# A change to a kernel

A Trainium2 kernel in raw Bass. Each change is traced through the code before it is run; then its result is given, and at the end why.

## The inputs

From the reference program:

~~~python
D_MODEL = 1024
BATCH = 1
SEQ = 512
DEPTH = 1
GRID_W = 64
N_HEADS = 16
HEAD_DIM = D_MODEL // N_HEADS
ATTN_WIDTH = N_HEADS * HEAD_DIM
WIN_ROWS = 8
WIN_COLS = 16
Q_COLS = 16
K_COLS = 32
N_CBLK = GRID_W // Q_COLS
LRU_WIDTH = D_MODEL
LRU_BLOCKS = 16
LRU_BLOCK = LRU_WIDTH // LRU_BLOCKS
LRU_C = 8.0
CONV_W = 4
CONV_LEFT = 2
D_FF = 2816
FFN_RES = 0.5
EPS = 1e-6
IN_WIDTH = 2 * LRU_WIDTH + 3 * ATTN_WIDTH + 2 * D_MODEL
DEPTH_2 = 2
HEAD_DIM_2 = 64
SC_WIDTH = 512
SC_TAPS = 3
DA_HEADS = 8
DA_WIDTH = DA_HEADS * HEAD_DIM_2
DA_PAIRS = ((128, 1), (512, 4), (2048, 16))
CC_WIDTH = 512
CC_TAPS = 31
SB_HEADS = 8
SB_WIDTH = SB_HEADS * HEAD_DIM_2
BLOCK_Q = 128
FFN_TAPS = 3
REL_BUCKETS = 32
REL_MAX_DIST = 2048
N_EVEN = (DEPTH_2 + 1) // 2
N_ODD = DEPTH_2 // 2
EVEN_IN = 3 * SC_WIDTH + 3 * DA_WIDTH
EVEN_MIX = SC_WIDTH + DA_WIDTH
ODD_IN = 2 * CC_WIDTH + 3 * SB_WIDTH
ODD_MIX = CC_WIDTH + SB_WIDTH
_drawn_inputs = setup_inputs
def setup_inputs(seed=0):
    out = dict(first_inputs(seed))
    for name, value in second_inputs(seed + 1).items():
        if name != "x":
            out[name + "_2"] = value
    return out
def setup_inputs(seed=0):
    import zlib
    import numpy as np
    out = dict(_drawn_inputs(seed))
    spreads = {}
    factors = {'norm_ffn1': 3.245,
     'norm_mix': 3.57,
     'q_norm': 8.0,
     'k_norm': 8.0,
     'rel_pos_bias': 14.614,
     'norm_ffn2': 13.157,
     'b_cc_2': 133.9,
     'ln_cc_b_2': 200.0,
     'b_ffn_conv_2': 123.933,
     'conv_b': 2.892,
     'norm_g_2': 18.804,
     'rel_bias_2': 63.088,
     'ln_cc_g_2': 64.0}
    for name, (base, spread) in spreads.items():
        noise = np.random.default_rng([zlib.crc32(name.encode()), seed]).standard_normal(out[name].shape)
        drawn = base * np.exp(spread * noise) if base else spread * noise
        out[name] = __import__('jax').numpy.asarray(drawn.astype(out[name].dtype))
    for name, factor in factors.items():
        out[name] = (out[name] * factor).astype(out[name].dtype)
    return out
~~~

## The kernel

This version passes the check below. Parts that the changes do not touch are left out, as marked.

~~~python
from collections import namedtuple
from contextlib import ExitStack
import numpy as np
import concourse.bass as bass
from concourse import mybir
P = 128
SEQ = 512
D = 1024
DT = D // P
FF = 2816
FT = FF // P
EPS = 1e-6
# ... lines 13 to 36 left out
def Names(**things):
    return namedtuple("Names", list(things))(**things)
def wait(eng, sem, value):
    if not (isinstance(value, int) and value <= 0):
        eng.wait_ge(sem, value)
def own_wait(eng, held):
    eng.sem_inc(held, 1)
class Stream:
# ... lines 45 to 47 left out
    def __init__(self, dram, bodies, per, K, early=False):
# ... lines 49 to 52 left out
        self.bank = {4: (0, 1, 2, 3), 5: (0, 1, 2, 3, 0), 6: (0, 1, 2, 3, 0, 1), 7: (0, 1, 2, 3, 0, 1, 2)}[per]
        self.n0 = Stream.units_before
        self.last, Stream.newest = Stream.newest, self
        self.early = 4 if early else 2
# ... lines 57 to 61 left out
    def before(self, kind, i, j):
        ring = self.raw if kind == "raw" else self.split
        back = next(b for b in range(1, self.per + 1) if ring[(j - b) % self.per] == ring[j])
        if isinstance(i, int) and i == 0 and j - back < 0:
            if self.last is None:
                return 0
            old = self.last
# ... lines 69 to 76 left out
def gated_recurrence_mixer(k, st, t, h1):
    bank, S, free, scratch = k.bank, k.S, k.free, k.scratch
    N = st.bodies
# ... lines 80 to 83 left out
    vT = scratch("m1", "vT", [SEQ])
# ... lines 85 to 101 left out
    v_tok = scratch("m1", "v_tok", [7, P])
# ... lines 103 to 108 left out
    M = k.sems("m1_", "evac gab_free zeroed sqk g2 g2p gth gelu qk_stat qk_rs qk_rr qkn conv gates gate_act t2_sqrt lru ix "
                      "v_tr v_ev scores biased negmax exps rden scaled p_tr p_ev pv bias_ready run_loaded gw_loaded "
                      "mask_loaded y1 gab yatt_used y_f y_hi y_ready hsum")
    PER = st.per
# ... lines 113 to 116 left out
    def load_params(sp, u):
        wait(sp, M.gates, 4 * u)
        src = t["gate_w"][u] if isinstance(u, int) else t["gate_w"][bass.ds(u, 1)].rearrange("a p g n -> p (a g) n")
        sp.dma_start(gate_w[:], src).then_inc(M.gw_loaded, 16)
        wait(sp, M.bias_ready, 8 * u)
        tab = t["rpb"]
        for r in range(ROWS):
            src = bass.AP(tensor=tab.tensor, offset=RPB_DR * RPB_W * 2 * u + (r * RPB_W + 1),
                          ap=[[1, 16], [RPB_DR * RPB_W, 2], [1, RUN]])
            sp.dma_start(run[r:P:ROWS], src).then_inc(M.run_loaded, 16)
    def sp(sp):
# ... lines 128 to 131 left out
        load_params(sp, 0)
        for j in range(5, PER):
            k.load_unit(sp, st, 0, j)
        for j in range(PER):
            k.load_unit(sp, st, 1, j)
            if j == 4:
                load_params(sp, 1)
        with sp.Fori(2, N) as u:
            for j in range(PER):
                k.load_unit(sp, st, u, j)
                if j == 4:
                    load_params(sp, u)
    def evac(act, u, j):
        act.wait_ge(S.mm_done, st.done(u, j))
        src = bank[st.bank[j]][:]
        if j == 0:
            wait(act, M.conv, 4 * u)
            act.activation(xr[:, 2:2 + SEQ], src, ACT.Copy).then_inc(M.evac, 1)
        elif j == 1:
            wait(act, M.gelu, 2 * u)
            act.activation(gr[:], src, ACT.Copy).then_inc(M.evac, 1)
        elif j in (2, 3):
            wait(act, M.qkn, 2 * u)
            act.activation(qk[:, j - 2], src, ACT.Copy).then_inc(M.evac, 1)
        elif j == 4:
            wait(act, M.v_tr, 2 * u)
            act.activation(perm(vT[:]), rows_of(src), ACT.Copy).then_inc(M.evac, 1)
# ... lines 159 to 161 left out
    def act_probs(act, p, s):
        act.wait_ge(M.negmax, 4 * p + (s + 1))
        for b in range(2):
            e = 2 * s + b
            act.activation(prob[:, s % 2, 256 * b:256 * b + 256], prob[:, s % 2, 256 * b:256 * b + 256], ACT.Exp,
                           bias=mx[:, e:e + 1], accum_out=den[:, e:e + 1]).then_inc(M.exps, 1)
    def act_probT(act, p, s):
        act.wait_ge(M.p_tr, 4 * p + (s + 1))
        wait(act, M.pv, 4 * p + (s - 1))
        act.activation(probT[:, s % 2], bank[6][:], ACT.Copy).then_inc(M.p_ev, 1)
# ... lines 172 to 184 left out
    def act(act, after):
        def body(p, units, prev, tail):
            u = p + 1
            def slot(j):
                if units and not (isinstance(u, int) and u == 0 and j < st.early):
                    k.split_hi(act, st, u, j)
                if not units and j < after.early:
                    k.split_hi(act, after, 0, j)
            slot(0)
            if tail:
                act_probT(act, p - 1, 2)
# ... lines 196 to 204 left out
            if tail:
                act_probT(act, p - 1, 3)
# ... lines 207 to 216 left out
            if tail:
                act.wait_ge(M.y_f, p)
                act.activation(k.tile_of(k.aH, p - 1), y[:], ACT.Copy).then_inc(M.y_hi, 1)
# ... lines 220 to 228 left out
            if prev:
# ... lines 230 to 235 left out
                act.activation(v_tok[:, 0:4], bank[6][:].rearrange("p (a n) -> p a n", a=4), ACT.Copy)\
                   .then_inc(M.v_ev, 1)
# ... lines 238 to 242 left out
            if prev:
                act.wait_ge(M.v_tr, 2 * p + 2)
                act.activation(v_tok[:, 4:7], bank[6][:, 0:384].rearrange("p (a n) -> p a n", a=3), ACT.Copy)\
                   .then_inc(M.v_ev, 1)
                act_probs(act, p, 0)
                act_probs(act, p, 1)
# ... lines 249 to 251 left out
            if prev:
                act_probT(act, p, 0)
                act_probs(act, p, 2)
                act_probs(act, p, 3)
                act_probT(act, p, 1)
        body(-1, True, False, False)
        body(0, True, True, False)
        with act.Fori(1, N - 1) as p:
            body(p, True, True, True)
        body(N - 1, False, True, True)
        act_probT(act, N - 1, 2)
        act_probT(act, N - 1, 3)
        act.wait_ge(M.y_f, N)
        act.activation(k.tile_of(k.aH, N - 1), y[:], ACT.Copy).then_inc(M.y_hi, 1)
    def dve_scores(dve, p, s):
        dve.wait_ge(M.scores, 4 * p + (s + 1))
        wait(dve, M.p_tr, 4 * p + (s - 1))
        if s == 0:
            dve.wait_ge(M.bias_ready, 8 * p + 8)
        hh, pr = s // 2, s % 2
        for b in range(2):
            e = 2 * s + b
            own_wait(dve, k.held_dve)
            dve.tensor_tensor_reduce(out=prob[:, s % 2, 256 * b:256 * b + 256],
                                     in0=bank[4 + s % 2][:, 256 * b:256 * b + 256], in1=bias[:, hh, 2 * pr + b],
                                     scale=1.0, scalar=-3.0e38, op0=ALU.add, op1=ALU.max,
                                     accum_out=mx[:, e:e + 1]).then_inc(M.biased, 1)
        dve.wait_ge(M.biased, 8 * p + (2 * s + 2))
        dve.tensor_scalar(mx[:, 2 * s:2 * s + 2], mx[:, 2 * s:2 * s + 2], -1.0, None, ALU.mult).then_inc(M.negmax, 1)
    def dve_scale(dve, p, s):
        dve.wait_ge(M.exps, 8 * p + (2 * s + 2))
        dve.reciprocal(den[:, 2 * s:2 * s + 2], den[:, 2 * s:2 * s + 2]).then_inc(M.rden, 1)
        dve.wait_ge(M.rden, 4 * p + (s + 1))
        pair = den[:, 2 * s:2 * s + 2]
        by = bass.AP(tensor=pair.tensor, offset=pair.offset, ap=[pair.ap[0], [1, 2], [0, 256]])
        both = prob[:, s % 2].rearrange("p (b n) -> p b n", b=2)
        dve.tensor_tensor(both, both, by, ALU.mult).then_inc(M.scaled, 1)
# ... lines 289 to 300 left out
    def dve_tail(dve, q):
        dve.wait_ge(M.pv, 4 * q + 4)
        dve.wait_ge(M.gab, 2 * q + 2)
        wait(dve, M.y_hi, q)
        wait(dve, M.y_ready, q)
# ... lines 306 to 308 left out
        dve.tensor_tensor(y[:], y[:], y1[:], ALU.add).then_inc(M.y_f, 1)
    def dve_low(dve, q):
        dve.wait_ge(M.y_hi, q + 1)
        dve.tensor_tensor(k.tile_of(k.aL, q), y[:], k.tile_of(k.aH, q).bitcast(F32), ALU.subtract)\
           .then_inc(M.y_ready, 1)
    def dve(dve, after):
        def body(p, units, prev, tail):
            u = p + 1
            def slot(j):
                if units and not (isinstance(u, int) and u == 0 and j < st.early):
                    k.split_lo(dve, st, u, j)
                if not units and j < after.early:
                    k.split_lo(dve, after, 0, j)
# ... lines 322 to 334 left out
            if tail:
                dve_tail(dve, p - 1)
            slot(3)
            if tail:
# ... lines 339 to 350 left out
            if prev:
                dve_scores(dve, p, 0)
                dve_scores(dve, p, 1)
                dve_scale(dve, p, 0)
                dve_scale(dve, p, 1)
                dve_lru(dve, p, 0)
            slot(6)
            if prev:
                dve_lru(dve, p, 1)
                dve_scores(dve, p, 2)
                dve_scale(dve, p, 2)
                dve_scores(dve, p, 3)
                dve_scale(dve, p, 3)
# ... lines 364 to 367 left out
        with dve.Fori(1, N - 1) as p:
            body(p, True, True, True)
        body(N - 1, False, True, True)
        dve_tail(dve, N - 1)
        dve_low(dve, N - 1)
    def y_ready(pe):
        return lambda f: pe.wait_ge(M.y_ready, f + 1)
    early = (0, 1, 2, 3, 4, 5)
    def pe_scores(pe, p, s):
# ... lines 377 to 382 left out
        for b in range(2):
            n = 2 * pr + b
            last = pe.matmul(bank[4 + s % 2][:, 256 * b:256 * b + 256],
# ... lines 386 to 388 left out
        last.then_inc(M.scores, 1)
    def pe_probT(pe, p, s):
        pe.wait_ge(M.scaled, 4 * p + (s + 1))
        if s == 0:
            pe.wait_ge(M.v_ev, 2 * p + 2)
        else:
            pe.wait_ge(M.p_ev, 4 * p + s)
        for n in range(4):
            last = pe.transpose(bank[6][:, P * n:P * n + P], prob[:, s % 2, P * n:P * n + P], k.ident[:])
        last.then_inc(M.p_tr, 1)
    def pe_pv(pe, p, s):
        hh, pr = s // 2, s % 2
        pe.wait_ge(M.p_ev, 4 * p + (s + 1))
        if s == 0:
            wait(pe, M.yatt_used, p)
        for b in range(2):
            n = 2 * pr + b
            off = KSTART[n] * ROWS
            for c in range(2):
                o_ = off + P * c
                vt = o_ // P if o_ % P == 0 else 4 + o_ // P
                last = pe.matmul(bank[7][64 * hh:64 * hh + 64, P * n:P * n + P], v_tok[:, vt, 64 * hh:64 * hh + 64],
                                 probT[:, s % 2, 256 * b + P * c:256 * b + P * c + P], start=c == 0, stop=c == 1)
        last.then_inc(M.pv, 1)
# ... lines 413 to 417 left out
    def pe(pe, h0, after):
        def body(p, units, prev, tail):
            u = p + 1
            def unit(j):
                if not units:
                    if 1 <= j <= after.early:
                        if j == 1:
                            pe.wait_ge(M.evac, PER * N)
                            for f in early:
                                y_ready(pe)(f)
                        k.proj_start(pe, after, j - 1, early)
# ... lines 429 to 436 left out
            unit(0)
            if tail:
                pe_pv(pe, p - 1, 2)
                pe_probT(pe, p - 1, 3)
# ... lines 441 to 445 left out
            if tail:
                pe_pv(pe, p - 1, 3)
            unit(1)
            if prev:
                for n in range(2):
                    pe.wait_ge(M.sqk, 2 * p + (n + 1))
                    if n == 0:
                        wait(pe, M.p_ev, 4 * p)
# ... lines 454 to 456 left out
            unit(2)
            if prev:
# ... lines 459 to 461 left out
                for n in range(4):
                    last = pe.transpose(bank[6][:, P * n:P * n + P], vT[:, P * n:P * n + P], k.ident[:])
                last.then_inc(M.v_tr, 1)
            unit(3)
            if prev:
                pe_scores(pe, p, 0)
                pe_scores(pe, p, 1)
                pe.wait_ge(M.v_ev, 2 * p + 1)
                for n in range(3):
                    last = pe.transpose(bank[6][:, P * n:P * n + P], vT[:, 64 + P * n:64 + P * n + P], k.ident[:])
                last.then_inc(M.v_tr, 1)
            unit(4)
            if prev:
                pe_probT(pe, p, 0)
                pe_scores(pe, p, 2)
            unit(5)
            if prev:
                pe.wait_ge(M.qk_rs, 4 * p + 2)
                pe_pv(pe, p, 0)
                pe_probT(pe, p, 1)
                pe_scores(pe, p, 3)
            unit(6)
            if prev:
                pe_pv(pe, p, 1)
                pe_probT(pe, p, 2)
# ... lines 487 to 489 left out
        with pe.Fori(1, N - 1) as p:
            body(p, True, True, True)
        body(N - 1, False, True, True)
        pe_pv(pe, N - 1, 2)
        pe_probT(pe, N - 1, 3)
        pe_pv(pe, N - 1, 3)
    def pool(pool):
        def body(p):
# ... lines 498 to 526 left out
            wait(pool, M.y_f, p)
# ... lines 528 to 536 left out
        with pool.Fori(1, N) as p:
            body(p)
    return Names(sp=sp, act=act, dve=dve, pe=pe, pool=pool, y_ready=y_ready, late=(6, 7))
def score_tile(i):
    return P * (i + 1)
def conv_attention_mixer(k, st, t, h1):
    bank, S, scratch = k.bank, k.S, k.scratch
    N, PER = st.bodies, st.per
# ... lines 545 to 550 left out
    yc = scratch("m2", "yc", [SEQ])
    y = scratch("m2", "y", [SEQ])
    qk = scratch("m2", "qk", [2, SEQ])
    vT = scratch("m2", "vT", [SEQ])
    prob = scratch("m2", "prob", [4, SEQ])
    probT = scratch("m2", "probT", [2, SEQ])
    v_tok = scratch("m2", "v_tok", [4, P])
# ... lines 558 to 563 left out
    M = k.sems("m2_", "evac cu cc yc yc_hi yc_low v_tr v_ev scores biased negmax exps rden scaled p_tr p_ev pv "
                      "bias_loaded tab_in tab_mm tab_sum tab_out y_f y_hi y_low")
    def load_params(act, u):
        wait(act, M.biased, 8 * u)
        for hh in range(2):
            src = bass.AP(tensor=t["dist_table"].tensor, offset=DIST * 2 * u + (DIST * hh + 1), ap=[[1, P], [1, SEQ]])
            act.dma_start(bias[:, hh], src).then_inc(M.bias_loaded, 16)
    def sp(sp):
# ... lines 572 to 578 left out
        with sp.Fori(1, N) as u:
            for j in range(PER):
                k.load_unit(sp, st, u, j)
    def evac(act, u, j):
        act.wait_ge(S.mm_done, st.done(u, j))
        src = bank[st.bank[j]][:]
        if j == 0:
            wait(act, M.yc, u)
            act.activation(gb[:], src, ACT.Copy).then_inc(M.evac, 1)
        elif j in (1, 2):
            wait(act, M.cu, u)
            act.activation((gc, xa)[j - 1][:], src, ACT.Copy).then_inc(M.evac, 1)
        elif j in (3, 4):
            wait(act, M.scores, 8 * u)
            act.activation(qk[:, j - 3], src, ACT.Copy, scale=0.125 if j == 3 else 1.0).then_inc(M.evac, 1)
        else:
            wait(act, M.v_tr, u)
            act.activation(vT[:], src, ACT.Copy).then_inc(M.evac, 1)
    def act_probs(act, p, s):
        w = score_tile(s % 4)
        act.wait_ge(M.negmax, 8 * p + (s + 1))
        act.activation(prob[:, s % 4, 0:w], prob[:, s % 4, 0:w], ACT.Exp, bias=mx[:, s:s + 1],
                       accum_out=den[:, s:s + 1]).then_inc(M.exps, 1)
    def act_probT(act, p, s):
        w = score_tile(s % 4)
        act.wait_ge(M.p_tr, 8 * p + (s + 1))
# ... lines 605 to 672 stand in the diff
        dve.wait_ge(M.scores, 8 * p + (s + 1))
        wait(dve, M.p_tr, 8 * p + (s - 3))
        if s == 0:
            dve.wait_ge(M.bias_loaded, 32 * p + 32)
        own_wait(dve, k.held_dve)
        dve.tensor_tensor_reduce(out=prob[:, i, 0:w], in0=bank[4 + s % 2][:, 0:w], in1=bias[:, hh, 0:w][:, ::-1],
                                 scale=1.0, scalar=-3.0e38, op0=ALU.add, op1=ALU.max,
                                 accum_out=mx[:, s:s + 1]).then_inc(M.biased, 1)
        dve.wait_ge(M.biased, 8 * p + (s + 1))
        dve.tensor_scalar(mx[:, s:s + 1], mx[:, s:s + 1], -1.0, None, ALU.mult).then_inc(M.negmax, 1)
    def dve_scale(dve, p, s):
        w = score_tile(s % 4)
        dve.wait_ge(M.exps, 8 * p + (s + 1))
        dve.reciprocal(den[:, s:s + 1], den[:, s:s + 1]).then_inc(M.rden, 1)
        dve.wait_ge(M.rden, 8 * p + (s + 1))
# ... lines 688 to 701 stand in the diff
                dve.wait_ge(M.cu, p + 1)
                dve.tensor_scalar(cc[:], cu[:], k.colr("w_sc_2", 8 + p), None, ALU.mult).then_inc(M.cc, 1)
                for n, shift in enumerate((1, 2)):
                    dve.wait_ge(M.cc, 3 * p + (n + 1))
                    dve.scalar_tensor_tensor(cc[:, shift:], cu[:, 0:SEQ - shift], k.colr("w_sc_2", 4 * (2 - shift) + p),
                                             cc[:, shift:], ALU.mult, ALU.add).then_inc(M.cc, 1)
# ... lines 708 to 757 stand in the diff
            pe.wait_ge(M.evac, PER * p + 5)
        wait(pe, M.biased, 8 * p + (s - 1))
        pe.matmul(bank[4 + s % 2][:, 0:score_tile(i)], qk[64 * hh:64 * hh + 64, 0, P * i:P * i + P],
                  qk[64 * hh:64 * hh + 64, 1, 0:score_tile(i)], start=True, stop=True).then_inc(M.scores, 1)
# ... lines 762 to 768 stand in the diff
            last = pe.transpose(bank[6][:, P * n:P * n + P], prob[:, s % 4, P * n:P * n + P], k.ident[:])
        last.then_inc(M.p_tr, 1)
    def pe_pv(pe, p, s):
# ... lines 772 to 788 stand in the diff
                                y_ready(pe)(f)
                        k.proj_start(pe, after, j - 1, early)
                    return
                if isinstance(u, int) and u == 0 and j < 2:
                    if j == 0:
                        k.first_products(pe, st, (bank[0][:], bank[1][:]), h0 - 8)
                    return
                back = next(b for b in range(1, PER + 1) if st.bank[(j - b) % PER] == st.bank[j])
# ... lines 797 to 856 stand in the diff
    TAPS = 31
    k.free("m3")
    a_half = scratch("m3", "a_half", [SEQ])
    tg = scratch("m3", "tg", [SEQ])
    gp = scratch("m3", "gp", [TAPS - 1 + SEQ])
    acc = scratch("m3", "acc", [SEQ])
    cv = scratch("m3", "cv", [4, SEQ])
    qk = scratch("m3", "qk", [2, SEQ])
    vT = scratch("m3", "vT", [SEQ])
# ... lines 866 to 870 left out
    v_tok = scratch("m3", "v_tok", [4, P])
    zeros = scratch("m3", "zeros", [SEQ])
    before = scratch("m3", "before", [P])
# ... lines 874 to 876 left out
    M = k.sems("m3_", "evac zeroed g cv v_tr v_ev scores masked sig scan aw_done a_tr a_ev pv mask_loaded y_f y_hi "
                      "y_low ln ln_mm ln_sq ln_rs silu yc_hi yc_low")
    def sp(sp):
# ... lines 880 to 883 left out
        with sp.Fori(1, N) as u:
            for j in range(PER):
                k.load_unit(sp, st, u, j)
    def evac(act, u, j):
        act.wait_ge(S.mm_done, st.done(u, j))
        src = bank[st.bank[j]][:]
        if j == 0:
            wait(act, M.g, u)
            act.activation(a_half[:], src, ACT.Copy, scale=0.5).then_inc(M.evac, 1)
        elif j == 1:
            wait(act, M.g, u)
            act.activation(tg[:], src, ACT.Tanh, scale=0.5).then_inc(M.evac, 1)
        elif j in (2, 3):
            wait(act, M.scores, 8 * u)
            act.activation(qk[:, j - 2], src, ACT.Copy).then_inc(M.evac, 1)
        else:
            wait(act, M.v_tr, u)
            act.activation(vT[:], src, ACT.Copy).then_inc(M.evac, 1)
# ... lines 902 to 908 left out
    def act_awT(act, p, s):
        w = score_tile(s % 4)
        act.wait_ge(M.a_tr, 8 * p + (s + 1))
        wait(act, M.pv, 8 * p + (s - 1))
        act.activation(awT[:, s % 2, 0:w], bank[6][:, 0:w], ACT.Copy).then_inc(M.a_ev, 1)
    def act(act, after):
        def body(p, units, prev):
            u = p + 1
            def slot(j):
                if units and not (isinstance(u, int) and u == 0 and j < st.early):
                    k.split_hi(act, st, u, j)
                if not units and j < after.early:
                    k.split_hi(act, after, 0, j)
# ... lines 922 to 932 left out
            if prev:
                act.wait_ge(M.v_tr, p + 1)
                act.activation(v_tok[:], bank[7][:].rearrange("p (a n) -> p a n", a=4), ACT.Copy).then_inc(M.v_ev, 1)
# ... lines 936 to 946 left out
            if prev:
# ... lines 948 to 952 left out
                act.wait_ge(M.y_f, p + 1)
                act.activation(k.tile_of(k.aH, p + 4), y[:], ACT.Copy).then_inc(M.y_hi, 1)
# ... lines 955 to 958 left out
        with act.Fori(1, N - 1) as p:
            body(p, True, True)
        body(N - 1, False, True)
# ... lines 962 to 972 left out
        for n in range(4):
            act.wait_ge(M.silu, n + 1)
            act.activation(k.aH[:, n], cv[:, n], ACT.Copy).then_inc(M.yc_hi, 1)
# ... lines 976 to 987 left out
    def dve_taps(dve, p, lo, hi):
        for n in range(lo, hi):
# ... lines 990 to 995 left out
            dst = acc[:] if n < TAPS - 1 else k.tile_of(cv, p)
            dve.scalar_tensor_tensor(dst, gp[:, n:n + SEQ], w, acc[:], ALU.mult, ALU.add).then_inc(M.cv, 1)
    def dve(dve, after):
        def body(p, units, prev):
            u = p + 1
            def slot(j):
                if units and not (isinstance(u, int) and u == 0 and j < st.early):
                    k.split_lo(dve, st, u, j)
                if not units and j < after.early:
                    k.split_lo(dve, after, 0, j)
# ... lines 1006 to 1032 left out
            if prev:
# ... lines 1034 to 1037 left out
                dve.wait_ge(M.pv, 8 * p + 8)
                wait(dve, M.y_low, p)
                dve.tensor_copy(y[:], bank[7][:]).then_inc(M.y_f, 1)
                dve.wait_ge(M.y_hi, p + 1)
                dve.tensor_tensor(k.tile_of(k.aL, p + 4), y[:], k.tile_of(k.aH, p + 4).bitcast(F32), ALU.subtract)\
                   .then_inc(M.y_low, 1)
# ... lines 1044 to 1050 left out
        with dve.Fori(1, N - 1) as p:
            body(p, True, True)
        body(N - 1, False, True)
# ... lines 1054 to 1059 left out
        for n in range(4):
            dve.tensor_tensor(cv[:, n], cv[:, n], bank[4][:], ALU.subtract).then_inc(M.ln, 1)
# ... lines 1062 to 1072 left out
        for n in range(4):
            dve.wait_ge(M.yc_hi, n + 1)
            dve.tensor_tensor(k.aL[:, n], cv[:, n], k.aH[:, n].bitcast(F32), ALU.subtract).then_inc(M.yc_low, 1)
    def y_ready(pe):
        return lambda f: pe.wait_ge(M.yc_low, f + 1) if f < 4 else pe.wait_ge(M.y_low, f - 3)
    early = (4, 5, 6)
# ... lines 1079 to 1085 left out
    def pe_awT(pe, p, s):
        pe.wait_ge(M.aw_done, 8 * p + (s + 1))
        wait(pe, M.a_ev, 8 * p + s)
        for n in range(s % 4 + 1):
            last = pe.transpose(bank[6][:, P * n:P * n + P], aw[:, s % 4, P * n:P * n + P], k.ident[:])
        last.then_inc(M.a_tr, 1)
    def pe_pv(pe, p, s):
        hh, i = s // 4, s % 4
        pe.wait_ge(M.a_ev, 8 * p + (s + 1))
        if s == 0:
            pe.wait_ge(M.v_ev, p + 1)
        for n in range(i + 1):
            last = pe.matmul(bank[7][64 * hh:64 * hh + 64, P * i:P * i + P], v_tok[:, n, 64 * hh:64 * hh + 64],
                             awT[:, s % 2, P * n:P * n + P], start=n == 0, stop=n == i)
        last.then_inc(M.pv, 1)
    def pe(pe, h0, after):
        def body(p, units, prev):
            u = p + 1
            def unit(j):
                if not units:
                    if 1 <= j <= after.early:
                        if j == 1:
                            pe.wait_ge(M.evac, PER * N)
                            for f in early:
                                y_ready(pe)(f)
                        k.proj_start(pe, after, j - 1, early)
# ... lines 1112 to 1119 left out
            unit(0)
            if prev:
# ... lines 1122 to 1124 left out
                wait(pe, M.y_f, p)
                for n in range(4):
                    last = pe.transpose(bank[7][:, P * n:P * n + P], vT[:, P * n:P * n + P], k.ident[:])
                last.then_inc(M.v_tr, 1)
            unit(1)
# ... lines 1130 to 1132 left out
            unit(2)
            if prev:
                pe_pv(pe, p, 0)
# ... lines 1136 to 1138 left out
                pe_pv(pe, p, 1)
                pe_awT(pe, p, 2)
            unit(3)
            if prev:
                pe_pv(pe, p, 2)
                pe_scores(pe, p, 5)
                pe_awT(pe, p, 3)
                pe_pv(pe, p, 3)
            unit(4)
            if prev:
                for s in (6, 7):
                    pe_scores(pe, p, s)
                    pe_awT(pe, p, s - 2)
                    pe_pv(pe, p, s - 2)
                for s in (6, 7):
                    pe_awT(pe, p, s)
                    pe_pv(pe, p, s)
        body(-1, True, False)
        body(0, True, True)
        with pe.Fori(1, N - 1) as p:
            body(p, True, True)
        body(N - 1, False, True)
# ... lines 1161 to 1164 left out
    def pool(pool):
        def body(p):
            for s in range(8):
                w = score_tile(s % 4)
                pool.wait_ge(M.scan, 8 * p + (s + 1))
                pool.wait_ge(M.sig, 16 * p + (2 * s + 2))
                wait(pool, M.a_tr, 8 * p + (s - 3))
                pool.tensor_tensor(aw[:, s % 4, 0:w], beta[:, s % 2, 0:w], later[:, s % 2, SEQ - w + 1:SEQ + 1], ALU.mult)\
                    .then_inc(M.aw_done, 1)
        body(0)
        with pool.Fori(1, N) as p:
            body(p)
    return Names(sp=sp, act=act, dve=dve, pe=pe, pool=pool, y_ready=y_ready, late=(7, 0, 1, 2, 3))
def build(nc, t, last_phase=99):
# ... lines 1179 to 1184 left out
    OUT1 = Stream(t["w_out"], 2, 4, 8, early=True)
# ... lines 1186 to 1188 left out
    OUT2 = Stream(t["w_out_even_2"], 2, 4, 8, early=True)
# ... lines 1190 to 1192 left out
    OUT3 = Stream(t["w_out_odd_2"], 2, 4, 8, early=True)
    GU4 = Stream(t["w_up_2b"], FT // 2, 4, 8)
    DN4 = Stream(t["w_down_2b"], 4, 4, 11)
    with ExitStack() as ctx:
# ... lines 1197 to 1211 left out
        aH = at("aH", [FT, SEQ], 26368, F32R)
        aL = at("aL", [FT, SEQ], 37632, F32R)
        cols = at("cols", [N_COLS], 48896)
        o = 48896 + -(-N_COLS // 8) * 8
        ident = at("ident", [P], o)
# ... lines 1217 to 1247 left out
        bank = [ctx.enter_context(nc.psum_tensor(f"bank{b}", [P, 512], F32)) for b in range(8)]
        def sems(prefix, names):
            return Names(**{n: ctx.enter_context(nc.semaphore(prefix + n)) for n in names.split()})
# ... lines 1251 to 1261 left out
        def tile_of(buf, n):
            return buf[:, n] if isinstance(n, int) else buf[:, bass.ds(n, 1)].rearrange("p a n -> p (a n)")
# ... lines 1264 to 1272 left out
        def split_hi(act, st, i, j):
            wait(act, S.mm_done, st.before("split", i, j))
            act.wait_ge(raw_loaded[st.raw[j]], st.loaded(i, j))
            act.activation(split_at(wH, st, j), raw_at(st, j), ACT.Copy).then_inc(S.hi_done, 1)
        def split_lo(dve, st, i, j):
            dve.wait_ge(S.hi_done, st.done(i, j))
            dve.tensor_tensor(split_at(wL, st, j), raw_at(st, j), split_at(wH, st, j).bitcast(F32),
                              ALU.subtract).then_inc(S.lo_done, 1)
        def products(pe, st, i, j, out, rhs, k0, ks, start, stop):
            xh, xl = rhs
            for k in ks:
# ... lines 1284 to 1286 left out
                last = pe.matmul(out, w_l, xh[:, k0 + k], start=False, stop=stop and k == ks[-1])
            return last
        def unit_product(pe, st, i, j, out, rhs, k0, start, stop, ready=None):
# ... lines 1290 to 1293 left out
            for k in range(st.K):
                ready(k0 + k)
                last = products(pe, st, i, j, out, rhs, k0, (k,), start and k == 0, stop and k == st.K - 1)
            last.then_inc(S.mm_done, 1)
        def first_products(pe, st, outs, h0):
            pe.wait_ge(S.lo_done, st.done(0, 1))
            for k in range(st.K):
                pe.wait_ge(S.h_ready, h0 + k + 1)
                last = [products(pe, st, 0, j, outs[j], (hH, hL), 0, (k,), k == 0, k == st.K - 1) for j in range(2)]
            for l in last:
# ... lines 1304 to 1318 left out
        def norm_act(act, c, pre, st, then_square, after_post):
# ... lines 1320 to 1329 left out
            if pre:
                for k in range(DT):
                    wait(act, S.mm_done, st.n0)
                    act.wait_ge(S.hf_done, 8 * c.pres + k + 1)
                    act.activation(hH[:, k], hf[:, k % 2], ACT.Copy).then_inc(S.hh_done, 1)
# ... lines 1335 to 1352 left out
        def norm_dve(dve, c, gain, pre, after_post):
# ... lines 1354 to 1356 left out
            if pre:
                b = 8 * c.pres
                for k in range(DT + 1):
# ... lines 1360 to 1364 left out
                    if k >= 1:
                        dve.wait_ge(S.hh_done, b + k)
                        dve.tensor_tensor(hL[:, k - 1], hf[:, (k - 1) % 2], hH[:, k - 1].bitcast(F32),
                                          ALU.subtract).then_inc(S.h_ready, 1)
# ... lines 1369 to 1381 left out
            def body(i, first):
                if first:
                    first_products(pe, st, (bank[0][:], bank[1][:]), hb)
                for j in range(2 if first else 0, 4):
                    if not first:
                        pe.wait_ge(S.prod_done, FT * c.ffns + 2 * i + (j // 2 - 1))
                    unit_product(pe, st, i, j, bank[j][:], (hH, hL), 0, True, True)
# ... lines 1389 to 1393 left out
        def ffn_act(act, c, st, conv, after):
# ... lines 1395 to 1408 left out
            def up(i, b):
                act.wait_ge(S.prod_done, f0 + 2 * i + b + 1)
                act.activation(tile_of(aH, 2 * i + b), prod[:, b], ACT.Copy).then_inc(S.ah_done, 1)
            for j in range(4):
                if j >= st.early:
# ... lines 1414 to 1416 left out
            def body(i, ip, first=False):
                for j in range(4):
                    split_hi(act, st, i, j)
                    (lambda: gate(ip, 1, 2, first), lambda: up(ip, 1), lambda: gate(i, 0, 0), lambda: up(i, 0))[j]()
# ... lines 1421 to 1429 left out
        def ffn_dve(dve, c, st, conv, after):
# ... lines 1431 to 1449 left out
            def low(i, b):
                dve.wait_ge(S.ah_done, f0 + 2 * i + b + 1)
                dve.tensor_tensor(tile_of(aL, 2 * i + b), prod[:, b], tile_of(aH, 2 * i + b).bitcast(F32),
                                  ALU.subtract).then_inc(S.a_ready, 1)
            for j in range(4):
                if j >= st.early:
# ... lines 1456 to 1460 left out
            def body(i, ip, first=False):
                split_lo(dve, st, i, 0)
                low(ip, 0)
                taps(ip, 1, 2)
                split_lo(dve, st, i, 1)
                product(ip, 1, 3, first)
                split_lo(dve, st, i, 2)
                low(ip, 1)
                taps(i, 0, 0)
                split_lo(dve, st, i, 3)
                product(i, 0, 1)
# ... lines 1472 to 1483 left out
        def proj_start(pe, st, j, ks):
            pe.wait_ge(S.lo_done, st.done(0, j))
            products(pe, st, 0, j, bank[j][:], (aH, aL), 0, ks, True, False)
        def proj_pe(pe, c, st, ready, late):
            upm = 2 if st.K == 11 else 1
            p0 = 8 * c.projs
            def body(i, first):
                for j in range(4):
                    m, part = j // upm, j % upm
                    per = 4 // upm
                    if part == 0 and not first:
                        pe.wait_ge(S.proj_ev, p0 + per * i + (m + 1 - per))
                    if first and late is not None:
                        for k in late:
                            if j == 0:
                                ready(k)
                            last = products(pe, st, 0, j, bank[m][:], (aH, aL), 0, (k,), False, k == late[-1])
                        last.then_inc(S.mm_done, 1)
                    else:
                        unit_product(pe, st, i, j, bank[m][:], (aH, aL), part * st.K, part == 0, part == upm - 1,
                                     ready if first and m == 0 else None)
            if late is None:
# ... lines 1506 to 1510 left out
        def proj_act(act, c, st, src, meanwhile, after):
# ... lines 1512 to 1514 left out
            def squares(i, j):
                if j % upm == upm - 1:
                    m = j // upm
                    act.wait_ge(S.proj_ev, p0 + per * i + (m + 1))
                    square_tile(act, q, per * i + m, tile_of(src, per * i + m), m % 2)
            for j in range(4):
                if j >= st.early:
# ... lines 1522 to 1524 left out
            def body(i, before):
                for j in range(4):
                    split_hi(act, st, i, j)
                    squares(before if j < 2 else i, (j - 2) % 4)
# ... lines 1529 to 1541 left out
        def proj_dve(dve, c, st, scale, meanwhile, after):
# ... lines 1543 to 1545 left out
            def take(i, j, last=False):
# ... lines 1547 to 1551 left out
                if scale is None:
                    dve.tensor_copy(tile_of(mixT, per * i + m), src).then_inc(S.proj_ev, 1)
                else:
                    x_m = tile_of(xT, per * i + m)
# ... lines 1556 to 1558 left out
            for j in range(4):
                if j >= st.early:
# ... lines 1561 to 1563 left out
            def body(i, before):
                for j in range(4):
                    split_lo(dve, st, i, j)
                    take(before if j < 2 else i, (j - 2) % 4)
# ... lines 1568 to 1582 left out
        k = Names(bank=bank, S=S, free=free, scratch=scratch, sems=sems, load_unit=load_unit, split_hi=split_hi,
                            split_lo=split_lo, unit_product=unit_product, first_products=first_products, proj_start=proj_start, hH=hH, hL=hL, aH=aH, aL=aL, tile_of=tile_of,
                            colat=colat, colr=colr, col=col, hbg=hbg, sp2=sp2, nsp4=nsp4, qg=qg, eps_col=eps_col, ident=ident,
# ... lines 1586 to 1609 left out
        def _(sp):
# ... lines 1611 to 1613 left out
            sp.dma_start(ident[:], t["ident"]).then_inc(S.consts, 16)
# ... lines 1615 to 1710 left out
        def _(pe):
# ... lines 1712 to 1714 left out
            for n, (kind, *rest) in enumerate(phases):
# ... lines 1716 to 1721 left out
                elif kind == "proj":
                    if phases[n - 1][0] == "ffn":
                        proj_pe(pe, c, rest[0], lambda f: pe.wait_ge(S.a_ready, FT * (c.ffns - 1) + f + 1), None)
                    else:
                        mixer = mixers[phases[n - 1][1]]
                        proj_pe(pe, c, rest[0], mixer.y_ready(pe), mixer.late)
# ... lines 1728 to 1759 left out
    before = np.where(np.arange(P)[None, :] < np.arange(P)[:, None], 0.0, NEG).astype(np.float32)
    return dict(ident=np.eye(P, dtype=np.float32), heads1=heads1, win_mask=win, dist_onehot=onehot, dist_add=add,
                before=before)
# ... lines 1763 to 1818 left out
~~~

## The check

Each version is built for the chip and then run in the instruction-level simulator with its race detector on. The run must end, and the outputs must be finite and agree with the reference within bounds. A version can fail by a data race, a semaphore race, a deadlock, NaN or inf, wrong values, a read of memory that it has not written, or a refusal by the build. The simulator fills memory that was never written with NaN and refuses most reads of bytes that still belong to an earlier tile. The race detector takes semaphore waits and drains, with what follows from them, as order. Queue order serves between TensorE's matmuls and transposes, except in the row-tile case below; on another engine it does not order a compute instruction's write after an earlier compute instruction's read, whatever the distance. It also counts as data races, when nothing orders them, two engines on one PSUM bank and 32-partition quadrant, reads included; two matmuls from different row tiles of one tiling mode into one bank and quadrant; and two Pool instructions in which different Q7 cores both read or both write the same 16 partitions, the cores being counted from each operand's start partition. A wait on an engine's compute instruction covers its earlier compute instructions. Most reads of SBUF or PSUM bytes last written under another tensor's name are refused, padding included.

## Change 1, to the kernel above

~~~diff
--- before.py
+++ after.py
@@ -605,68 +605,71 @@
         wait(act, M.pv, 8 * p + (s - 1))
         act.activation(probT[:, s % 2, 0:w], bank[6][:, 0:w], ACT.Copy).then_inc(M.p_ev, 1)
     def act(act, after):
-        def body(p, units, prev):
+        def body(p, units, prev, tail):
             u = p + 1
             def slot(j):
                 if units and not (isinstance(u, int) and u == 0 and j < st.early):
                     k.split_hi(act, st, u, j)
-                if not units and j < after.early:
+                if prev and not units and j < after.early:
                     k.split_hi(act, after, 0, j)
             slot(0)
             if prev:
+                evac(act, p, 3)
                 evac(act, p, 4)
+            if tail:
+                act_probT(act, p - 1, 4)
+                act_probs(act, p - 1, 6)
+                act_probT(act, p - 1, 5)
+                act_probs(act, p - 1, 7)
             slot(1)
             if prev:
                 evac(act, p, 5)
+            if tail:
+                if prev:
+                    load_params(act, p)
+                act_probT(act, p - 1, 6)
+                act_probT(act, p - 1, 7)
             slot(2)
             if prev:
-                act.wait_ge(M.yc, p + 1)
-                act.activation(k.tile_of(k.aH, p), yc[:], ACT.Copy).then_inc(M.yc_hi, 1)
                 act_probs(act, p, 0)
                 act_probs(act, p, 1)
+            if tail:
+                act.wait_ge(M.y_f, p)
+                act.activation(k.tile_of(k.aH, p + 3), y[:], ACT.Copy).then_inc(M.y_hi, 1)
             if units:
                 evac(act, u, 0)
             slot(3)
             if prev:
+                act.wait_ge(M.yc, p + 1)
+                act.activation(k.tile_of(k.aH, p), yc[:], ACT.Copy).then_inc(M.yc_hi, 1)
                 act.wait_ge(M.v_tr, p + 1)
-                act.activation(v_tok[:], bank[7][:].rearrange("p (a n) -> p a n", a=4), ACT.Copy).then_inc(M.v_ev, 1)
-                act_probs(act, p, 2)
-                act_probT(act, p, 0)
-                act_probs(act, p, 3)
-                act_probT(act, p, 1)
+                act.activation(v_tok[:], bank[6][:].rearrange("p (a n) -> p a n", a=4), ACT.Copy).then_inc(M.v_ev, 1)
             if units:
                 evac(act, u, 1)
             slot(4)
             if prev:
-                act_probs(act, p, 4)
-                act_probT(act, p, 2)
-                act_probs(act, p, 5)
-                act_probT(act, p, 3)
+                act_probT(act, p, 0)
+                act_probs(act, p, 2)
+                act_probT(act, p, 1)
+                act_probs(act, p, 3)
             if units:
                 evac(act, u, 2)
             slot(5)
             if prev:
-                act_probs(act, p, 6)
-                act_probT(act, p, 4)
-                act_probs(act, p, 7)
-                act_probT(act, p, 5)
-                act_probT(act, p, 6)
-                act_probT(act, p, 7)
-                act.wait_ge(M.y_f, p + 1)
-                act.activation(k.tile_of(k.aH, p + 4), y[:], ACT.Copy).then_inc(M.y_hi, 1)
-            if units:
-                evac(act, u, 3)
-                if prev:
-                    load_params(act, u)
-        body(-1, True, False)
+                act_probT(act, p, 2)
+                act_probs(act, p, 4)
+                act_probT(act, p, 3)
+                act_probs(act, p, 5)
+        body(-1, True, False, False)
         act.wait_ge(M.tab_sum, 2)
         act.dma_start(t["dist_table"], table[0:8, :]).then_inc(M.tab_out, 16)
         act.wait_ge(M.tab_out, 16)
         load_params(act, 0)
-        body(0, True, True)
+        body(0, True, True, False)
         with act.Fori(1, N - 1) as p:
-            body(p, True, True)
-        body(N - 1, False, True)
+            body(p, True, True, True)
+        body(N - 1, False, True, True)
+        body(N, False, False, True)
     def dve_scores(dve, p, s):
         hh, i = s // 4, s % 4
         w = score_tile(i)
@@ -688,14 +691,20 @@
         dve.tensor_scalar(prob[:, s % 4, 0:w], prob[:, s % 4, 0:w], den[:, s:s + 1], None, ALU.mult)\
            .then_inc(M.scaled, 1)
     def dve(dve, after):
-        def body(p, units, prev):
+        def body(p, units, prev, tail):
             u = p + 1
             def slot(j):
                 if units and not (isinstance(u, int) and u == 0 and j < st.early):
                     k.split_lo(dve, st, u, j)
-                if not units and j < after.early:
+                if prev and not units and j < after.early:
                     k.split_lo(dve, after, 0, j)
             slot(0)
+            if tail:
+                dve_scores(dve, p - 1, 6)
+                dve_scores(dve, p - 1, 7)
+                dve_scale(dve, p - 1, 6)
+                dve_scale(dve, p - 1, 7)
+            slot(1)
             if prev:
                 dve.wait_ge(M.evac, PER * p + 3)
                 dve.tensor_tensor(cu[:], gc[:], xa[:], ALU.mult).then_inc(M.cu, 1)
@@ -708,50 +717,49 @@
                 dve.wait_ge(M.cc, 3 * p + 3)
                 wait(dve, M.yc_low, p)
                 dve.tensor_tensor(yc[:], cc[:], gb[:], ALU.mult).then_inc(M.yc, 1)
-            slot(1)
             slot(2)
-            if prev:
-                dve_scores(dve, p, 0)
-                dve_scores(dve, p, 1)
+            if tail:
+                dve.wait_ge(M.pv, 8 * p)
+                wait(dve, M.y_low, p - 1)
+                dve.tensor_copy(y[:], bank[7][:]).then_inc(M.y_f, 1)
+            if prev:
+                for s in (0, 1):
+                    dve_scores(dve, p, s)
+                for s in (0, 1):
+                    dve_scale(dve, p, s)
+            if tail:
+                dve.wait_ge(M.y_hi, p)
+                dve.tensor_tensor(k.tile_of(k.aL, p + 3), y[:], k.tile_of(k.aH, p + 3).bitcast(F32), ALU.subtract)\
+                   .then_inc(M.y_low, 1)
+            slot(3)
+            if prev:
                 dve.wait_ge(M.yc_hi, p + 1)
                 dve.tensor_tensor(k.tile_of(k.aL, p), yc[:], k.tile_of(k.aH, p).bitcast(F32), ALU.subtract)\
                    .then_inc(M.yc_low, 1)
-                dve_scale(dve, p, 0)
-                dve_scale(dve, p, 1)
-            slot(3)
+            slot(4)
             if prev:
                 for s in (2, 3):
                     dve_scores(dve, p, s)
                     dve_scale(dve, p, s)
-            slot(4)
+            slot(5)
             if prev:
                 for s in (4, 5):
                     dve_scores(dve, p, s)
                     dve_scale(dve, p, s)
-            slot(5)
-            if prev:
-                for s in (6, 7):
-                    dve_scores(dve, p, s)
-                    dve_scale(dve, p, s)
-                dve.wait_ge(M.pv, 8 * p + 8)
-                wait(dve, M.y_low, p)
-                dve.tensor_copy(y[:], bank[7][:]).then_inc(M.y_f, 1)
-                dve.wait_ge(M.y_hi, p + 1)
-                dve.tensor_tensor(k.tile_of(k.aL, p + 4), y[:], k.tile_of(k.aH, p + 4).bitcast(F32), ALU.subtract)\
-                   .then_inc(M.y_low, 1)
-        body(-1, True, False)
+        body(-1, True, False, False)
         dve.wait_ge(M.tab_in, 48)
         for n, (a, b) in enumerate(((0, HALF_W), (HALF_W, DIST))):
             dve.wait_ge(M.tab_mm, n + 1)
             dve.tensor_tensor(table[0:8, a:b], bank[6 + n][0:8, 0:b - a], dist_add[0:8, a:b], ALU.add)\
                .then_inc(M.tab_sum, 1)
-        body(0, True, True)
+        body(0, True, True, False)
         with dve.Fori(1, N - 1) as p:
-            body(p, True, True)
-        body(N - 1, False, True)
+            body(p, True, True, True)
+        body(N - 1, False, True, True)
+        body(N, False, False, True)
     def y_ready(pe):
         return lambda f: pe.wait_ge(M.yc_low, f + 1) if f < 4 else pe.wait_ge(M.y_low, f - 3)
-    early = (0, 1, 2, 4, 5, 6)
+    early = (0, 1, 2, 4, 5)
     def pe_scores(pe, p, s):
         hh, i = s // 4, s % 4
         if s == 0:
@@ -762,7 +770,7 @@
     def pe_probT(pe, p, s):
         pe.wait_ge(M.scaled, 8 * p + (s + 1))
         if s == 0:
-            wait(pe, M.p_ev, 8 * p)
+            pe.wait_ge(M.v_ev, p + 1)
         else:
             pe.wait_ge(M.p_ev, 8 * p + s)
         for n in range(s % 4 + 1):
@@ -772,17 +780,17 @@
         hh, i = s // 4, s % 4
         pe.wait_ge(M.p_ev, 8 * p + (s + 1))
         if s == 0:
-            pe.wait_ge(M.v_ev, p + 1)
+            wait(pe, M.y_f, p)
         for n in range(i + 1):
             last = pe.matmul(bank[7][64 * hh:64 * hh + 64, P * i:P * i + P], v_tok[:, n, 64 * hh:64 * hh + 64],
                              probT[:, s % 2, P * n:P * n + P], start=n == 0, stop=n == i)
         last.then_inc(M.pv, 1)
     def pe(pe, h0, after):
-        def body(p, units, prev):
+        def body(p, units, prev, tail):
             u = p + 1
             def unit(j):
                 if not units:
-                    if 1 <= j <= after.early:
+                    if prev and 1 <= j <= after.early:
                         if j == 1:
                             pe.wait_ge(M.evac, PER * N)
                             for f in early:
@@ -797,60 +805,62 @@
                 wait(pe, M.evac, PER * u + (j - back + 1))
                 k.unit_product(pe, st, u, j, bank[st.bank[j]][:], (k.hH, k.hL), 0, True, True)
             unit(0)
+            if tail:
+                pe_pv(pe, p - 1, 6)
+                pe_pv(pe, p - 1, 7)
             if prev:
                 pe_scores(pe, p, 0)
                 pe_scores(pe, p, 1)
+            unit(1)
+            if prev:
                 pe.wait_ge(M.evac, PER * p + 6)
-                wait(pe, M.y_f, p)
+                wait(pe, M.p_ev, 8 * p)
                 for n in range(4):
-                    last = pe.transpose(bank[7][:, P * n:P * n + P], vT[:, P * n:P * n + P], k.ident[:])
+                    last = pe.transpose(bank[6][:, P * n:P * n + P], vT[:, P * n:P * n + P], k.ident[:])
                 last.then_inc(M.v_tr, 1)
-            unit(1)
+            unit(2)
             if prev:
                 pe_probT(pe, p, 0)
                 pe_scores(pe, p, 2)
-            unit(2)
-            if prev:
-                pe_pv(pe, p, 0)
                 pe_probT(pe, p, 1)
                 pe_scores(pe, p, 3)
+            unit(3)
+            if prev:
+                pe_pv(pe, p, 0)
+                pe_probT(pe, p, 2)
                 pe_scores(pe, p, 4)
                 pe_pv(pe, p, 1)
-                pe_probT(pe, p, 2)
-            unit(3)
-            if prev:
+                pe_probT(pe, p, 3)
                 pe_scores(pe, p, 5)
+            unit(4)
+            if prev:
                 pe_pv(pe, p, 2)
-                pe_probT(pe, p, 3)
+                pe_probT(pe, p, 4)
                 pe_scores(pe, p, 6)
-            unit(4)
-            if prev:
                 pe_pv(pe, p, 3)
-                pe_probT(pe, p, 4)
+                pe_probT(pe, p, 5)
                 pe_scores(pe, p, 7)
+            unit(5)
+            if prev:
                 pe_pv(pe, p, 4)
-                pe_probT(pe, p, 5)
-            unit(5)
-            if prev:
+                pe_probT(pe, p, 6)
                 pe_pv(pe, p, 5)
-                pe_probT(pe, p, 6)
-                pe_pv(pe, p, 6)
                 pe_probT(pe, p, 7)
-                pe_pv(pe, p, 7)
-        body(-1, True, False)
+        body(-1, True, False, False)
         pe.wait_ge(M.tab_in, 48)
         pe.matmul(bank[6][0:8, 0:HALF_W], buckets[0:32, 0:8], buckets[0:32, 8:8 + HALF_W], start=True, stop=True)\
           .then_inc(M.tab_mm, 1)
         pe.matmul(bank[7][0:8, 0:DIST - HALF_W], buckets[0:32, 0:8], buckets[0:32, 8 + HALF_W:8 + DIST], start=True,
                   stop=True).then_inc(M.tab_mm, 1)
         pe.wait_ge(M.tab_sum, 2)
-        body(0, True, True)
+        body(0, True, True, False)
         with pe.Fori(1, N - 1) as p:
-            body(p, True, True)
-        body(N - 1, False, True)
+            body(p, True, True, True)
+        body(N - 1, False, True, True)
+        body(N, False, False, True)
     def pool(pool):
         pass
-    return Names(sp=sp, act=act, dve=dve, pe=pe, pool=pool, y_ready=y_ready, late=(3, 7))
+    return Names(sp=sp, act=act, dve=dve, pe=pe, pool=pool, y_ready=y_ready, late=(3, 6, 7))
 def stick_mixer(k, st, t, h1):
     bank, S, scratch = k.bank, k.S, k.scratch
     N, PER = st.bodies, st.per
~~~

### Trace

1. The hunks, in order.
 - ACT body: gains `tail`. `evac(act, p, 3)` moves from the end of body p-1 to just after slot 0 of body p. probT 4..7 and probs 6, 7 of pair p-1 move into body p, behind the evacs. `load_params`, `y_hi` and `yc_hi` move, and v_tok now reads bank 6.
 - ACT calls: four arguments, plus `body(N, False, False, True)`.
 - DVE body: scores and scale 6, 7 and the `y_f`/`y_low` work move into the tail; `cu`/`yc` follow slot 1; `yc_low` follows slot 3. `early` becomes (0, 1, 2, 4, 5).
 - PE helpers: `pe_probT` s=0 waits `v_ev`; `pe_pv` s=0 waits `y_f`.
 - PE body: vT transposes go to bank 6; scores, probT and pv are spread over later units; pv 6, 7 become the tail. `late` becomes (3, 6, 7).

2. Operands of the new calls. v_tok is copied PSUM to SBUF by ACT from bank 6, and ScalarE may read PSUM. Four transposes of 128 fp32 columns fill one 2 KiB bank, which is legal. The final `body(N, ...)` has `units` and `prev` false, so slots and units issue nothing and only the tails run. No shape changes.

3. Bank 6 in body 0. The table matmul writes bank 6, DVE reads it into `table` and raises `tab_sum`, and PE holds `pe.wait_ge(M.tab_sum, 2)` before body 0. The vT transposes then write bank 6. Does the first probT overwrite them too soon? `pe.wait_ge(M.v_ev, p + 1)` holds PE until ACT's copy has completed. In later pairs `wait(pe, M.p_ev, 8 * p)` keeps the vT transposes behind the last probT copy. Closed.

4. Bank 7. The pair's first pv waits `wait(pe, M.y_f, p)`, and `y_f` is raised by the DVE copy out of bank 7. For p=0 the wait is skipped, but DVE's table read of bank 7 is covered by `tab_sum`. Closed.

5. ACT's order in body 0 (p=0, u=1), with N=4 (512 channels in tiles of 128):
 - `evac(0,3)` and `evac(0,4)` test `wait(act, M.scores, 8 * u)` with u=0, so both are skipped.
 - evac 5, probs 0 and 1, evac(1,0), `yc_hi`, `v_ev`, evac(1,1), probT 0, probs 2, probT 1, probs 3, evac(1,2), probT 2, probs 4, probT 3, probs 5.

 Body 0 therefore raises `p_ev` exactly four times, for s=0..3.

6. PE's order in body 0. Unit 0: scores 0, 1. Unit 1: vT. Unit 2: probT 0, scores 2, probT 1, scores 3. Unit 3: pv 0, probT 2, scores 4, pv 1, probT 3, scores 5. Unit 4: pv 2, probT 4, scores 6, pv 3, probT 5, scores 7. `pe_scores` adds one to `M.scores` each, so before probT 5 the count is 7 (s=0..6).

7. Does PE reach probT 5? probT 4 needs `p_ev` 4, from ACT's probT 3 in body 0, and scaled 5, from DVE's slot 5. pv 3 needs `p_ev` 4. Scores 6 waits `biased` 5, which DVE's scores 4 supplies. On the printed lines these can be met; how many split buffers a slot waits for is left out.

8. probT 5 executes `pe.wait_ge(M.p_ev, 8 * p + s)` with p=0, s=5: `p_ev` must reach 5. The fifth increment is `act_probT(act, p - 1, 4)` in ACT's tail of body 1. Where does it stand? After slot 0, ACT has `evac(act, p, 3)`, `evac(act, p, 4)`, and only then `if tail: act_probT(act, p - 1, 4)`.

9. What does `evac(act, 1, 3)` wait on? First `S.mm_done` for unit (1,3), which PE runs at unit 3 of body 0, so it is met. Then, for `j in (3, 4)`, `wait(act, M.scores, 8 * u)` with u=1: `scores` must reach 8. The eighth increment is scores 7 of pair 0, which PE issues right after probT 5.

10. The cycle closes. PE stands at probT 5 for `p_ev` 5; ACT stands at `evac(1,3)` for `scores` 8; scores 7 sits behind PE's wait and probT 4's copy behind ACT's. Can either queue pass its wait? The Trainium skill's tensor-engine page lets PE pull LDWEIGHTS ahead but keeps matmuls in program order, and calls ScalarE strict FIFO. No other printed line raises `p_ev` or `scores`. Before the change `evac(u, 3)` stood after probT 4..7, so `scores` 8 was already on its way; the move made the loop.

11. Do middle trips differ? In any body p, `evac(p,3)` needs `scores` 8p and PE's probT(p-1,5) needs `p_ev` 8(p-1)+5, so the knot is the same. It is met at p=1, in the first Fori trip.

12. Remaining places, briefly. `load_params(act, p)` waits `biased` 8p, which DVE's tail after slot 0 supplies. `early` drops f=6 because y tile 2 is now finished in body N-1's tail, and `late` takes it up. The `y_hi` index `p + 3` equals the former (p-1)+4. Nothing here fails sooner.

13. Weighing. The circular wait between PE and ACT follows from printed waits and queue order alone, on every schedule, in pair 0 of the mixer. No race was found in the body that runs before it. The forecast is that the run stops in a deadlock.

Verdict before the run: it deadlocks (chance of passing: 3 in 100).

### Result

The version deadlocked.

~~~text
DeadlockException: Deadlock detected!
simulate(): machine quiescent with 14 timeline(s) still parked — deadlock:
  Core 0: PE waits for ACT, ACT waits for PE.
  The program has branches, so an instruction said to be still to come may never run.
  Core 0: PE is stuck at I-9441 (Matmult, kernel.py:777): m2_p_ev (Sem190) is 4 and must be >= 5. ACT I-2214 (Activation, kernel.py:606) would add 1, but comes 6 instructions after I-2198, where ACT is stuck; 19 more instructions would add to it.
  Core 0: ACT is stuck at I-2198 (Activation, kernel.py:593): m2_scores (Sem183) is 7 and must be >= 8. PE I-9444 (Matmult, kernel.py:768) would add 1, but comes 2 instructions after I-9441, where PE is stuck; 16 more instructions would add to it.
  Core 0: PL is stuck at I-12330 (EventSemaphore, just before kernel.py:1182): m3_scan (Sem209) is 0 and must be >= 1. DVE I-5750 (TensorScalarPtr, kernel.py:996) would add 1, but comes 421 instructions after I-4903, where DVE is stuck; 23 more instructions would add to it.
  Core 0: DVE is stuck at I-4903 (RegisterAlu, just before kernel.py:681): m2_scores (Sem183) is 7 and must be >= 8. PE I-9444 (Matmult, kernel.py:768
~~~

## Trying a fix

Step 10 names it: PE's probT 5 needs `m2_p_ev` 5 and finds 4; ACT's `evac(act, 1, 3)` needs `m2_scores` 8 and finds 7. DVE's cut entry shows that same 7. probT 4 and 5 must precede both qk evacuations, so the tail moves ahead.

~~~diff
--- before.py
+++ after.py
@@ -614,7 +614,4 @@
                     k.split_hi(act, after, 0, j)
             slot(0)
-            if prev:
-                evac(act, p, 3)
-                evac(act, p, 4)
             if tail:
                 act_probT(act, p - 1, 4)
@@ -622,4 +619,7 @@
                 act_probT(act, p - 1, 5)
                 act_probs(act, p - 1, 7)
+            if prev:
+                evac(act, p, 3)
+                evac(act, p, 4)
             slot(1)
             if prev:
~~~

ACT's probT 4 raises `p_ev` to 5, so PE issues probT 5 and scores 7 before ACT asks for `scores` 8. `probs` 6 and 7 need DVE scores that follow only slot 0, and PE's next unit 0 still finds its evacuation later. The `evac` count keeps its order, and probT 6 and 7 stay after `evac(act, p, 5)`, whose waits are met. The risk is a hidden race or an omitted wait in the last bodies. Chance of passing: 85 in 100.

The patched version passed the check.

The run confirms that the cycle is gone in the simulator; the patched version was not run on a chip. It cures the fault by order, with no wait loosened. "probT 4 and 5 must precede both qk evacuations" asks too much: scores 7 stands behind PE's probT 5, which waits for `p_ev` 5, and ACT's probT 4 raises that fifth count. By the printed lines it would be enough to put ACT's probT 4 ahead of the evacuations; that order was not run. Both evacuations now also queue behind `probs` 6, probT 5 and `probs` 7, giving up their earlier place on ACT.

## Why change 1 failed

The deciding rule is that each queue stops at its first unmet wait. The Trainium skill's tensor-engine page calls ScalarE strict FIFO and keeps matmuls in program order, so a chip would likely hang too (not run). Before the change, `evac(act, u, 3)` stood behind all of the previous pair's probT calls on ACT, so its wait on `scores` could not hold back a copy that PE needed.

The trace in hindsight. Steps 8 to 10 decided it, and the message agrees with them. Step 5's N=4 rests on left-out lines, though the `k.tile_of(k.aH, p + 4)` indexing fits four pairs. Step 7 left the slot waits open; the message settles that PE did reach probT 5. Step 12 says only that its places do not fail sooner; the patched version, which keeps the `load_params` place, `early` and `late`, passed the check with them.

To carry over. When a change puts a wait ahead of other work on one queue, within a body or across bodies, check what the wait counts: if another engine can issue that increment only after it has waited for the work behind the wait, directly or through further engines, the queues lock.
